# A change to a kernel

A Trainium2 kernel in raw Bass. Each change is traced through the code before it is run; then its result is given, and at the end why.

## The inputs

From the reference program:

~~~python
D_MODEL = 1024
BATCH = 1
SEQ = 256
DEPTH = 2
N_MEM = 256
EPS = 1e-6
MOBA_HEADS = 8
MOBA_HEAD_DIM = 64
MOBA_BLOCK = 256
MOBA_TOPK = 3
MOBA_Q_CHUNK = 64
A_WIDTH = MOBA_HEADS * MOBA_HEAD_DIM
POOL_WINDOWS = (2, 4, 8, 16)
POOL_GROUP = 128
POOL_WIDTH = POOL_GROUP * len(POOL_WINDOWS)
EV_IN = 3 * A_WIDTH + POOL_WIDTH
EV_MIX = A_WIDTH + POOL_WIDTH
SGU_GROUPS = 4
SGU_GROUP = 128
SGU_CHUNK = 128
SGU_WIDTH = SGU_GROUPS * SGU_GROUP
DN_HEADS = 4
DN_HEAD_DIM = 128
DN_WIDTH = DN_HEADS * DN_HEAD_DIM
DN_CONV = 4
DN_CHUNK = 64
OD_SPLITS = [2 * SGU_WIDTH, 2 * SGU_WIDTH + 3 * DN_WIDTH,
             2 * SGU_WIDTH + 4 * DN_WIDTH, 2 * SGU_WIDTH + 4 * DN_WIDTH + DN_HEADS]
OD_IN = 2 * SGU_WIDTH + 4 * DN_WIDTH + 2 * DN_HEADS
OD_MIX = SGU_WIDTH + DN_WIDTH
XATTN_HEADS = 4
XATTN_HEAD_DIM = D_MODEL // XATTN_HEADS
D_FF = 256 * ((8 * D_MODEL // 3 + 255) // 256)
FFN_CONV = 3
N_EVEN = (DEPTH + 1) // 2
N_ODD = DEPTH // 2
RET_HEADS = 4
RET_DK = 256
NSA_HD = 64
def setup_inputs(seed=0):
    out = dict(first_inputs(seed))
    for name, value in second_inputs(seed + 1).items():
        if name != "x":
            out[name + "_2"] = value
    return out
def setup_inputs(seed=0):
    import zlib
    import numpy as np
    out = dict(_drawn_inputs(seed))
    spreads = {}
    factors = {'mem_norm': 8.0,
     'norm_xattn': 8.0,
     'sgu_ln_g': 8.0,
     'sgu_ln_b': 8.0,
     'sgu_b': 6.03,
     'dn_norm_g': 6.533,
     'norm_mix_g_2': 5.153,
     'cmp_pos_k_2': 8.0,
     'cmp_pos_v_2': 8.0,
     'norm_ffn_g_2': 5.214,
     'norm_final_g_2': 5.466}
    for name, (base, spread) in spreads.items():
        noise = np.random.default_rng([zlib.crc32(name.encode()), seed]).standard_normal(out[name].shape)
        drawn = base * np.exp(spread * noise) if base else spread * noise
        out[name] = __import__('jax').numpy.asarray(drawn.astype(out[name].dtype))
    for name, factor in factors.items():
        out[name] = (out[name] * factor).astype(out[name].dtype)
    return out
~~~

## The kernel

This version passes the check below. Parts that the changes do not touch are left out, as marked.

~~~python
from contextlib import ExitStack
import math
import numpy as np
import concourse.bass as bass
from concourse import mybir
F32 = mybir.dt.float32
F32R = mybir.dt.float32r
ALU = mybir.AluOpType
ACT = mybir.ActivationFunctionType
AX = mybir.AxisListType
P = 128
SEQ = 256
TT = SEQ // P
D = 1024
KT = D // P
EPS = 1e-6
# ... lines 17 to 29 left out
CMP_LEN, CMP_STRIDE = 32, 16
N_CMP = (SEQ - CMP_LEN) // CMP_STRIDE + 1
# ... lines 32 to 38 left out
HELD = 4
# ... lines 40 to 49 left out
def constants():
# ... lines 51 to 61 left out
        for lo, hi, k0, q0 in ((0, 256, 0, 0), (256, 384, 128, 128)):
# ... lines 63 to 74 left out
    end = np.arange(N_CMP) * CMP_STRIDE + CMP_LEN - 1
# ... lines 76 to 110 left out
        self.full, self.empty = full, empty
        self.used = [0] * len(full)
        self.uses = {}
    def take(self, pe, key, b):
        n = self.used[b]
        assert key not in self.uses, key
        self.uses[key] = (b, n)
        self.used[b] += 1
        if n:
            pe.wait_ge(self.empty[b], n)
    def wait_full(self, eng, key):
        b, n = self.uses[key]
        eng.wait_ge(self.full[b], n + 1)
    def wait_emptied(self, eng, key):
        b, n = self.uses[key]
        eng.wait_ge(self.empty[b], n + 1)
class Steps:
    def __init__(self, sem, names):
        self.sem, self.names, self.marked = sem, names, 0
    def mark(self, name):
        assert self.names[self.marked % len(self.names)] == name, (name, self.names[self.marked % len(self.names)])
        self.marked += 1
        return self.sem, 1
    def after(self, name, i=0):
        return self.sem, i * len(self.names) + self.names.index(name) + 1
def build(nc, I, consts, out):
    ctx = ExitStack()
    with ctx:
# ... lines 139 to 145 left out
        x_hi = sb("x_hi", [P, KT, SEQ], F32R)
        x_lo = sb("x_lo", [P, KT, SEQ], F32R)
        w_hi = sb("w_hi", [P, HELD, PIECE], F32R)
        w_lo = sb("w_lo", [P, HELD, PIECE], F32R)
        xs = sb("xs", [P, TT, D])
        E = sb("E", [P, 4, 512])
        PT = sb("PT", [P, 2, 512])
        ident = sb("ident", [P, P])
# ... lines 154 to 170 left out
        half = sb("half", [P, 8])
        stats = sb("stats", [P, 8, 6])
        mv = sb("mv", [P, 8, 2])
        small = sb("small", [P, 24, 8])
        wba = sb("wba", [P, KT, 8])
        dn_row = sb("dn_row", [P, 2, 4])
        dn_g = sb("dn_g", [P, P])
# ... lines 178 to 199 left out
        c_level, o = at(o, 6, P)
# ... lines 201 to 223 left out
        d_gate, o = at(o, TT, 512)
        d_cv, o = at(o, 12, SEQ)
# ... lines 226 to 228 left out
        d_kd, o = at(o, 8, P)
        d_A, o = at(o, 8, P)
        d_QK, o = at(o, 8, P)
        o_inv = o
        d_B, o = at(o, 8, P)
        d_U, o = at(o, 8, P)
        d_T, o = at(o, 8, P)
        d_X, o = at(o, 8, P)
        d_state, o = at(o, 4, P)
        assert o <= REGION, o
        d_zu, o2 = at(o_inv, TT, 512)
        d_zv, o2 = at(o2, TT, 512)
        d_lng, o2 = at(o2, 512)
        d_lnb, o2 = at(o2, 512)
        d_ws, o2 = at(o2, 4, P)
        d_wsT, o2 = at(o2, 4, P)
# ... lines 245 to 284 left out
        d_vn = d_cv[:, 8:12, :].rearrange("p a b -> p (a b)").rearrange("p (e n) -> p e n", e=2)
        d_wT, d_u = d_B, d_T
        onehot = [E[:, 0, :], E[:, 1, :]]
        gain_row = xnT[:, 0:4, :].rearrange("p a b -> p (a b)")
        bank = [ctx.enter_context(nc.psum_tensor(f"bank{b}", [P, 512], F32)) for b in range(8)]
        full = [sem(f"bank_full{b}") for b in range(8)]
        empty = [sem(f"bank_empty{b}") for b in range(8)]
# ... lines 292 to 297 left out
        mixed_hi_ready = sem("mixed_hi_ready")
# ... lines 299 to 325 left out
        sgu = sem("sgu_rstd")
        sgu_stats = sem("sgu_stats")
        dn_act = sem("dn_act_steps")
        dn_dve = sem("dn_dve_steps")
        dn_pool = sem("dn_pool_steps")
# ... lines 331 to 457 left out
        def before_norm(key):
# ... lines 459 to 461 left out
            last = {"x": "mix", "f": "xo" if L < 2 else "out"}[key[1]]
# ... lines 463 to 466 left out
                return lambda k: g_both[:, k:k + 1]
            name = {"m": "norm_mix", "x": "norm_xattn", "f": "norm_ffn"}[key[1]] + ("_g_2" if L >= 2 else "")
            r0 = ROWS[name][0] + 8 * (L % 2)
            return lambda k: vecs[:, r0 + k:r0 + k + 1]
        def turned_bank(key, k):
# ... lines 472 to 482 stand in the diff
        xs_table = PT[0:NSA_HEADS, 0, 0:3 * P]
        scratch = nc.dram_tensor("distance_table", (P, NSA_HEADS, 3 * P), F32, kind="Internal").ap()
        class Head:
            def __init__(self, key, seq, ring_at, **kw):
                self.key, self.seq, self.at, self.kw = key, seq, ring_at, kw
        def causal_block1():
            out = []
            for a in range(A_HEADS):
                out.append(Head(("A", a), a, a, cross=False, n_exp=a,
                                q=lambda t, a=a: e_qT[:, a // 2, t * P:(t + 1) * P],
                                k=lambda n, a=a: e_kz[:, a, 0:n], bias=c_causal, gate=None,
                                v=lambda j, a=a: e_vz[:, j, a // 2, (a % 2) * P:(a % 2 + 1) * P],
                                half=(a // 2) % 2, first=a % 2 == 0, last=a % 2 == 1,
# ... lines 496 to 503 left out
        def nsa_heads(i):
            out = []
            for a in range(NSA_HEADS):
                for b, (kk, vv) in enumerate(((n_ks, n_vs), (n_kw, n_vw))):
                    g, par, n = a // 8, a % 2, 2 * a + b
                    out.append(Head(("N", i, n), 16 + i * 32 + n, n, cross=False, n_exp=8 + i * 32 + n,
# ... lines 510 to 514 left out
                                    half=(a // 2) % 2, first=(a % 2 == 0 and b == 0), last=(a % 2 == 1 and b == 1),
# ... lines 516 to 520 left out
        def _(pe):
            mm, tr = nc.tensor.matmul, nc.tensor.transpose
            def unit_at(name):
                return wait_landed(pe, name), 2 * (index[name] % 2)
            x_parts = (x_hi, x_lo)
# ... lines 526 to 544 left out
            def split_channel_major(name, x_hi, x_lo, key=None, second_half=None):
                b0 = 2 * (index[name] % 2)
                for p in range(PIECES):
# ... lines 548 to 554 left out
                    if p == 2 and second_half:
                        second_half()
# ... lines 557 to 559 left out
                    for k in range(4):
# ... lines 561 to 563 left out
                        stop = kh == 1 and k == 3 and (c % 2 == 1 or name not in AFTER_NORM)
                        m = mm(out_, view(w_hi)[:, k, :], x_hi[:, 4 * kh + k, :], start=start, stop=False)
                        if k == 0:
                            m.then_inc(piece_started, 1)
                        mm(out_, view(w_hi)[:, k, :], x_lo[:, 4 * kh + k, :], start=False, stop=False)
# ... lines 569 to 575 stand in the diff
                for k in range(KT):
                    if k == 2 and second_half:
                        second_half()
                    if k == 4 and after:
                        after()
# ... lines 581 to 586 stand in the diff
                        m = mm(bank[b0 + t][:, :], hi, view(w_hi), start=k == 0, stop=False)
                        if t == 0:
                            m.then_inc(piece_started, 1)
                        mm(bank[b0 + t][:, :], hi, view(w_lo), start=False, stop=False)
                        m = mm(bank[b0 + t][:, :], lo, view(w_hi), start=False, stop=k == KT - 1)
                        if k == KT - 1:
                            m.then_inc(full[b0 + t], 1)
            def rows_projection(tag, n_units, x_hi, x_lo, tiles, ready, before_last=None):
# ... lines 595 to 597 left out
                for u in range(n_units):
                    name = f"{tag}{u}"
                    ready(u)
                    for p in range(pieces(name)):
# ... lines 602 to 607 left out
                        for t in range(TT):
                            b = 2 * t + n
                            hi, lo = x_hi[:, kt, t * P:(t + 1) * P], x_lo[:, kt, t * P:(t + 1) * P]
# ... lines 611 to 633 left out
            def token_major(name, xT, c0=0, n=512, width=512, finish=True, banks=None, **kw):
                if name in SPLIT:
                    return split_token_major(name, *xT, **kw)
                s, b0 = unit_at(name)
                w = ring[:, s, 0:KT * width].rearrange("p (k n) -> p k n", k=KT)
                for t in range(TT):
                    b = banks[t] if banks else b0 + t
                    B.take(pe, (name, "t", t), b)
                    for k in range(KT):
                        m = mm(bank[b][:, 0:n], xT[:, k, t * P:(t + 1) * P], w[:, k, c0:c0 + n],
                               start=k == 0, stop=k == KT - 1)
                    m.then_inc(full[b], 1)
                if finish:
                    unit_done()
# ... lines 648 to 691 left out
            def values(hd):
# ... lines 693 to 706 left out
                first = kw["first"]
                if kw["extra"] is not None:
# ... lines 709 to 712 left out
                    first = False
# ... lines 714 to 813 left out
            for g in range(SGU_G):
                m = tr(bank[5][:, g * P:(g + 1) * P], d_ws[:, g, :], ident[:, :])
# ... lines 816 to 821 left out
            m.then_inc(full[4], 1)
            token_major("odg", x_parts)
            def token_major_heads(n, c0, b0):
                for t in range(TT):
                    B.take(pe, (n, t), b0 + t)
# ... lines 827 to 832 stand in the diff
            B.wait_emptied(pe, "wsT")
            for t in range(TT):
                B.take(pe, ("sgu", t), 6 + t)
                for g in range(SGU_G):
                    m = mm(bank[6 + t][:, g * P:(g + 1) * P], d_wsT[:, g, :], d_zv[:, t, g * P:(g + 1) * P], start=True, stop=True)
                m.then_inc(full[6 + t], 1)
            pe.wait_ge(*DA.after("silu2"))
            token_major_heads("vN", 8, 2)
            pe.wait_ge(*DV.after("squares"))
# ... lines 842 to 847 left out
            pe.wait_ge(*DV.after("g"))
# ... lines 849 to 852 left out
            for n, src, step in (("rowa", d_U, "diag_a"), ("rowb", d_T, "diag_b")):
                pe.wait_ge(*DV.after(step))
# ... lines 855 to 858 left out
            for n, c0, b0 in (("kk", 4, 0), ("kq", 0, 2)):
                for t in range(TT):
                    B.take(pe, (n, t), b0 + t)
                    for a in range(4):
                        m = mm(bank[b0 + t][:, a * P:(a + 1) * P], d_cv[:, 4 + a, t * P:(t + 1) * P],
# ... lines 864 to 875 stand in the diff
                        m = mm(bank[4 + t][:, a * P:(a + 1) * P], d_B[:, c, :], d_U[:, c, :], start=True, stop=True)
# ... lines 877 to 894 stand in the diff
                    m = mm(bank[4 + t][:, a * P:(a + 1) * P], d_kb[:, c, :], d_U[:, c, :], start=True, stop=True)
                m.then_inc(full[4 + t], 1)
                B.take(pe, ("u", t), 6 + t)
                for a in range(4):
# ... lines 899 to 941 stand in the diff
                L = 2 + i
                key, ffn_key = f"{L}m", f"{L}f"
                channel_major(f"{L}qr0", x_parts, key=key, second_half=lambda: turn_h(key, 1))
                channel_major(f"{L}qr1", x_parts)
                spread_rstd(key)
                for j in range(2):
                    channel_major(f"{L}kr{j}", x_parts)
                for j in range(4):
                    token_major(f"{L}vr{j}", x_parts)
                pe.wait_ge(rotated, i * 8 + 8)
                for a in range(RET_HEADS):
                    b = 4 + a % 2
                    B.take(pe, ("rs", L, a), b)
                    for lo, hi, k0, q0 in ((0, 256, 0, 0), (256, 384, P, P)):
# ... lines 956 to 1069 left out
        def _(sp):
# ... lines 1071 to 1093 left out
            def load_constants():
                for dst, name in ((c_pool.rearrange("p a b c -> p (a b c)"), "pool"), (c_causal, "causal"), (c_cum, "cum"),
# ... lines 1096 to 1098 left out
                    sp.dma_start(dst, consts[:, c:c + w]).then_inc(const_loads, 16)
                c = CONST["level0"][0]
                sp.dma_start(c_level.rearrange("p a b -> p (a b)"), consts[:, c:c + 6 * P]).then_inc(const_loads, 16)
                sp.dma_start(e_poolw, I["pool_w"][0].rearrange("g c d -> c g d")).then_inc(const_loads, 16)
                sp.dma_start(wba[:, :, :], I["od_w_in"][0][:, 3072:3080].rearrange("(k p) n -> p k n", p=P)).then_inc(const_loads, 16)
                sp.dma_start(dn_row[:, 0, :], I["dn_dt_bias"].broadcast_to([P, 4])).then_inc(const_loads, 16)
                sp.dma_start(dn_row[:, 1, :], I["dn_a_log"].broadcast_to([P, 4])).then_inc(const_loads, 16)
                sp.dma_start(dn_g[:, :], I["dn_norm_g"].broadcast_to([P, P])).then_inc(const_loads, 16)
                assert CONST_LOADS == 16
            for n, (name, halves) in enumerate(units):
# ... lines 1109 to 1112 left out
                for dst, src in halves:
                    sp.dma_start(dst(n % RING), src).then_inc(landed[n % RING], 16)
# ... lines 1115 to 1120 left out
        def _(pool):
            tt, ts = nc.gpsimd.tensor_tensor, nc.gpsimd.tensor_scalar
# ... lines 1123 to 1126 left out
            def reciprocal_rms(key):
                pool.wait_ge(ms_ready, RMS.index(key) + 1)
                if key == "mem":
                    tt(rstd2[:, :], ms2[:, :], half[:, 0:2], ALU.pow).then_inc(rstd_ready, 1)
# ... lines 1131 to 1134 left out
                else:
                    tt(rstd[:, :], ms[:, :], half[:, 0:2], ALU.pow).then_inc(rstd_ready, 1)
            def remainders(*names, first=0, end=None):
                for name in names:
                    for p in range(first, end or pieces(name)):
                        pool.wait_ge(w_hi_ready, first_piece[name] + (p + 1))
                        src, view = piece_of(name, index[name] % RING, p)
                        tt(view(w_lo), src, view(w_hi), ALU.subtract).then_inc(w_lo_ready, 1)
# ... lines 1143 to 1154 left out
            def ffn(L):
                remainders(f"{L}up0")
                reciprocal_rms(f"{L}f")
                remainders(*[f"{L}up{j}" for j in range(1, FF_UNITS)], *[f"{L}down{j}" for j in range(DOWN_UNITS)])
            ffn(0)
            remainders("ozu")
            reciprocal_rms("1m")
            nc.gpsimd.memset(d_xp[:, :, 0:DN_CONV - 1], 0.0)
            nc.gpsimd.memset(d_state, 0.0).then_inc(*DP.mark("zero_xp"))
            remainders("ozv", "odq", "odk")
            pool.wait_ge(*SG.after("stats"))
            ts(mv[:, 0:2, 1], mv[:, 0:2, 1], EPS, None, ALU.add)
            pool.drain()
            tt(mv[:, 0:2, 1], mv[:, 0:2, 1], half[:, 0:2], ALU.pow).then_inc(*sgu_pool.mark("rstd"))
# ... lines 1169 to 1186 stand in the diff
            for i in range(2):
                L = 2 + i
                remainders(f"{L}qr0")
                if i == 0:
                    reciprocal_rms("leave")
                    remainders(f"{L}qr1")
                    reciprocal_rms(f"{L}m")
                else:
                    reciprocal_rms(f"{L}m")
                    remainders(f"{L}qr1")
                remainders(f"{L}kr0", f"{L}kr1", f"{L}vr0")
                remainders(f"{L}vr1", f"{L}vr2", f"{L}vr3", f"{L}gr0")
                for r in range(8):
# ... lines 1200 to 1206 left out
                    tt(mv[:, r:r + 1, 1], mv[:, r:r + 1, 1], half[:, 0:1], ALU.pow).then_inc(gn_rstd, 1)
# ... lines 1208 to 1223 left out
        def _(act):
            A = nc.scalar.activation
            def copy(o, i_, **kw):
                return A(o, i_, ACT.Copy, **kw)
            def round_weights(name, first=0, end=None):
                if name not in SPLIT:
                    return
                s = wait_landed(act, name)
                for p in range(first, end or pieces(name)):
                    if first_piece[name] or p >= HELD:
                        act.wait_ge(piece_started, first_piece[name] + (p - HELD + 2))
                    src, view = piece_of(name, s, p)
                    copy(view(w_hi), src).then_inc(w_hi_ready, 1)
            def mixed_high(*name):
                for t in range(TT):
                    for q in range(2):
                        B.wait_full(act, (*name, t, q))
                        copy(x_hi[:, 4 * q:4 * q + 4, t * P:(t + 1) * P],
                             bank[4 + 2 * t + q][:, :].rearrange("p (a b) -> p a b", a=4)).then_inc(mixed_hi_ready, 1)
            def high_x(key, ks):
                z, g = NORMS.index(key), gains(key)
                for k in ks:
                    half_key, src = turned_bank(key, k)
                    B.wait_full(act, half_key)
                    copy(x_hi[:, k, :], src, scale=g(k)).then_inc(x_hi_ready, 1)
# ... lines 1249 to 1263 left out
            def exps(hd):
                kw, r = hd.kw, hd.at % 4
                if kw["cross"]:
# ... lines 1267 to 1269 left out
                    A(E[:, r, SEQ:512], bank[b][:, SEQ:512], ACT.Exp, bias=nmax[:, r, 1:2],
                      accum_out=sums[:, r, 1:2]).then_inc(empty[b], 1)
                else:
                    B.wait_emptied(act, (hd.key, "S"))
                    A(E[:, r, 0:P], E[:, r, 0:P], ACT.Exp, bias=nmax[:, r, 0:1], scale=-1.0, accum_out=sums[:, r, 0:1])
                    A(E[:, r, P:384], E[:, r, P:384], ACT.Exp, bias=nmax[:, r, 1:2], scale=-1.0,
                      accum_out=sums[:, r, 1:2]).then_inc(exp_ready, 1)
# ... lines 1277 to 1322 left out
            def ffn_conv(L):
# ... lines 1324 to 1336 left out
                for j in range(FF_UNITS):
# ... lines 1338 to 1344 left out
                    A(bank[4 + j % 2][:, :], f_y[j % 2][:, 0:2, :].rearrange("p a b -> p (a b)"), ACT.Silu).then_inc(ff_act, 1)
# ... lines 1346 to 1350 left out
            def load_block2():
                act.dma_start(gain_row, I["final_norm"].rearrange("(o n) -> o n", o=1).broadcast_to([P, D])).then_inc(gain_loads, 16)
                for dst, name in ((c_cos, "cos"), (c_sin, "sin"), (c_decay.rearrange("p a b -> p (a b)"), "decay"),
                                  (c_cmp.rearrange("p a b -> p (a b)"), "cmpmask")):
                    c, w = CONST[name]
                    act.dma_start(dst, consts[:, c:c + w]).then_inc(block2_loads, 16)
# ... lines 1357 to 1364 left out
            act.dma_start(d_lng, I["sgu_ln_g"].broadcast_to([P, 512])).then_inc(params_loaded, 16)
            act.dma_start(d_lnb, I["sgu_ln_b"].broadcast_to([P, 512])).then_inc(params_loaded, 16)
# ... lines 1367 to 1371 left out
            def silu(j):
                act.wait_ge(*DV.after(f"conv{j}"))
                v = d_cv[:, 4 * j:4 * j + 4, :]
                A(v, v, ACT.Silu).then_inc(*DA.mark(f"silu{j}"))
# ... lines 1376 to 1385 left out
            m.then_inc(*DA.mark("beta"))
            act.wait_ge(*DV.after("shifted"))
            A(small[:, 1, :], small[:, 0, :], ACT.Abs).then_inc(*DA.mark("abs"))
# ... lines 1389 to 1392 left out
            A(small[:, 3, :], small[:, 2, :], ACT.Ln, bias=1.0).then_inc(*DA.mark("softplus"))
            B.wait_full(act, "gc")
            copy(small[:, 6:8, :].rearrange("p a b -> p (a b)"), bank[5][:, 0:16])
            A(small[:, 8:10, :].rearrange("p a b -> p (a b)"), bank[5][:, 16:32], ACT.Exp).then_inc(empty[5], 1)
            B.wait_emptied(act, "ss")
            A(small[:, 10:12, :].rearrange("p a b -> p (a b)"), small[:, 20:22, :].rearrange("p a b -> p (a b)"),
              ACT.Ln).then_inc(*DA.mark("rates"))
            act.wait_ge(*DV.after("logs"))
            A(small[:, 16:19, :].rearrange("p a b -> p (a b)"), small[:, 16:19, :].rearrange("p a b -> p (a b)"),
              ACT.Exp).then_inc(*DA.mark("factors"))
            act.wait_ge(*DV.after("shift_a"))
            for c in range(8):
                m = A(d_A[:, c, :], d_A[:, c, :], ACT.Exp, bias=small[:, 14, c:c + 1], scale=-1.0)
            m.then_inc(*DA.mark("decay_a"))
            act.wait_ge(*DV.after("shift_b"))
            for c in range(8):
                m = A(d_QK[:, c, :], d_QK[:, c, :], ACT.Exp, bias=small[:, 15, c:c + 1])
            m.then_inc(*DA.mark("decay_b"))
            eye = ident[:, :].rearrange("p (o n) -> p o n", o=1).broadcast_to([P, 8, P])
            for t in range(TT):
                B.wait_full(act, ("rowa", t))
# ... lines 1414 to 1428 stand in the diff
            for i in range(2):
                L = 2 + i
                first_unit(f"{L}qr0", f"{L}m")
                for name in ("qr1", "kr0", "kr1", "vr0"):
                    round_weights(f"{L}{name}")
# ... lines 1434 to 1438 left out
                def retention_high(a):
                    for t in range(TT):
                        B.wait_full(act, ("rT", L, a, t))
                        copy(rt_hi[:, 4 * a:4 * a + 4, t * P:(t + 1) * P],
# ... lines 1443 to 1471 left out
                for t in range(TT):
                    B.wait_full(act, (f"{L}kv_c", "t", t))
                    copy(n_vw[:, t, :, 64:P], bank[4 + t][:, 0:P].rearrange("p (a b) -> p a b", a=2), scale=rstd[:, t:t + 1])
                    A(n_gate[:, t, :], bank[4 + t][:, P:P + 48], ACT.Sigmoid, scale=rstd[:, t:t + 1]).then_inc(empty[4 + t], 1)
                round_weights(f"{L}qn0", 0, HELD - 1)
                act.wait_ge(*ND.after("x", i))
                for j in range(2):
                    B.wait_full(act, ("hid", L, j))
                    A(n_hid[j], bank[6][0:2 * N_CMP, 0:256], ACT.Gelu_apprx_tanh).then_inc(empty[6], 1)
# ... lines 1481 to 1495 left out
                A(n_pc[:, :, :, 0:N_CMP].rearrange("p t a n -> p (t a) n"), n_pc[:, :, :, 0:N_CMP].rearrange("p t a n -> p (t a) n"),
                  ACT.Exp).then_inc(*NA.mark("exp"))
# ... lines 1498 to 1522 left out
            act.dma_start(gain_row, I["norm_final_g_2"].rearrange("(o n) -> o n", o=1).broadcast_to([P, D])).then_inc(gain_loads, 16)
        @block.vector
        def _(dve):
            tt, ts, stt = nc.vector.tensor_tensor, nc.vector.tensor_scalar, nc.vector.scalar_tensor_tensor
            drain = nc.vector.drain
            def spread(v, *shape):
                return v.rearrange("p (n o) -> p n o", o=1).broadcast_to([v.shape[0], v.shape[1], shape[0]])
            def two(v):
                return v.rearrange("p (a n) -> p a n", a=1).broadcast_to([v.shape[0], 2, v.shape[1]])
            def mean_square(src, dst):
# ... lines 1533 to 1541 left out
                stt(dst, h_mv[:, :, 1], EPS, dst, ALU.add, ALU.add).then_inc(ms_ready, 1)
            def add_half(key, n):
                for t, k in enumerate(before_norm(key)[n]):
# ... lines 1545 to 1547 left out
                    tt(v, bank[b][:, :], v, ALU.add).then_inc(empty[b], 1)
            def low_x(key, ks):
                z, g = NORMS.index(key), gains(key)
                for k in ks:
                    half_key, src = turned_bank(key, k)
                    dve.wait_ge(x_hi_ready, KT * z + k + 1)
                    stt(x_lo[:, k, :], src, g(k), x_hi[:, k, :], ALU.mult, ALU.subtract).then_inc(empty[4 + k % 4], 1)
# ... lines 1555 to 1570 left out
            def evacuate_split(key, where):
                B.wait_full(dve, key)
                b = B.uses[key][0]
                hi, lo = x_hi[where], x_lo[where]
                src = bank[b][:, :].rearrange("p (a b) -> p a b", a=hi.shape[1])
                nc.vector.tensor_copy(hi, src)
                drain()
                tt(lo, src, hi, ALU.subtract).then_inc(empty[b], 1)
            def split_memory():
                drain()
                for q in range(2):
                    nc.vector.tensor_copy(mem_hi[:, 4 * q:4 * q + 4, :], memT[:, 4 * q:4 * q + 4, :])
                drain()
                for q in range(2):
                    m = tt(mem_lo[:, 4 * q:4 * q + 4, :], memT[:, 4 * q:4 * q + 4, :], mem_hi[:, 4 * q:4 * q + 4, :], ALU.subtract)
                m.then_inc(mem_split, 1)
            def evacuate_turned(*name, i=0):
                for t in range(TT):
                    for q in range(2):
                        B.wait_full(dve, (*name, t, q))
                        dve.wait_ge(mixed_hi_ready, 4 * i + 2 * t + q + 1)
                        v = np.s_[:, 4 * q:4 * q + 4, t * P:(t + 1) * P]
                        tt(x_lo[v], bank[4 + 2 * t + q][:, :].rearrange("p (a b) -> p a b", a=4), x_hi[v],
                           ALU.subtract).then_inc(empty[4 + 2 * t + q], 1)
            def finish():
                for n in range(2):
                    for t in range(TT):
                        B.wait_full(dve, ("3down", t, n))
                        v = h[:, t, n * 512:(n + 1) * 512]
                        tt(v, bank[2 * t + n][:, :], v, ALU.add).then_inc(empty[2 * t + n], 1)
# ... lines 1601 to 1604 left out
                for n in range(2):
                    for t in range(TT):
                        v = h[:, t, n * 512:(n + 1) * 512]
                        stt(v, v, rstd[:, t:t + 1], gain_row[:, n * 512:(n + 1) * 512], ALU.mult, ALU.mult).then_inc(h_done, 1)
# ... lines 1609 to 1644 left out
            def evacuate(key, dst):
# ... lines 1646 to 1650 left out
                nc.vector.tensor_copy(dst, src).then_inc(empty[b], 1)
            dve.wait_ge(first_loads, FIRST_LOADS * 16)
            def evacuate_scaled(key, dst, scale=1.0):
                b = B.uses[key][0]
                B.wait_full(dve, key)
                stt(dst, bank[b][:, :].rearrange("p (a b) -> p a b", a=2), scale, two(R_b[:, :]), ALU.mult, ALU.mult).then_inc(empty[b], 1)
# ... lines 1657 to 1670 left out
            for t in range(TT):
                ts(xs[:, t, :], i_mem[:, t, :], rstd2[:, t:t + 1], None, ALU.mult).then_inc(xs_ready, 1)
# ... lines 1673 to 1801 left out
            tt(d_wsT, bank[5][:, :].rearrange("p (a b) -> p a b", a=4),
               c_upper.rearrange("p (o n) -> p o n", o=1).broadcast_to([P, 4, P]), ALU.mult).then_inc(empty[5], 1)
# ... lines 1804 to 1810 left out
            m.then_inc(*DV.mark("vn"))
            B.wait_emptied(dve, ("ozu", "t", 1))
            b0 = ROWS["sgu_b"][0]
            for t in range(TT):
                B.wait_full(dve, ("sgu", t))
# ... lines 1816 to 1819 left out
            dve.wait_ge(*DA.after("silu1"))
            tt(d_sq, d_cv[:, 0:8, :], d_cv[:, 0:8, :], ALU.mult).then_inc(*DV.mark("squares"))
# ... lines 1822 to 1824 left out
            dve.wait_ge(*DA.after("beta"))
# ... lines 1826 to 1829 left out
            nc.vector.tensor_copy(small[:, 22, 0:1], small[:, 0, 0:1]).then_inc(*DV.mark("shifted"))
            dve.wait_ge(*DA.after("softplus"))
            stt(small[:, 4, :], small[:, 0, :], 0.0, small[:, 3, :], ALU.max, ALU.add)
            drain()
            stt(pair(4), pair(4), -1.0, small[:, 19:20, 0:4].broadcast_to([P, 2, 4]), ALU.mult, ALU.mult).then_inc(*DV.mark("g"))
            B.wait_full(dve, "ss")
            ts(small[:, 20:22, :].rearrange("p a b -> p (a b)"), bank[4][:, 0:16], EPS, None, ALU.add).then_inc(empty[4], 1)
            dve.wait_ge(*DA.after("rates"))
# ... lines 1838 to 1850 left out
            nc.vector.tensor_copy(small[:, 22, 0:1], small[:, 15, 0:1]).then_inc(*DV.mark("logs"))
            eye = ident[:, :].rearrange("p (o n) -> p o n", o=1).broadcast_to([P, 8, P])
            for dst, s, step in ((d_U, 12, "diag_a"), (d_T, 13, "diag_b")):
                tt(dst, eye, spread(S(s), P), ALU.mult).then_inc(*DV.mark(step))
            for dst, n, mask, op, step in ((d_A, "rowa", c_dmask, ALU.add, "shift_a"), (d_QK, "rowb", c_dmask_t, ALU.subtract, "shift_b")):
                for t in range(TT):
                    B.wait_full(dve, (n, t))
                    tt(dst[:, 4 * t:4 * t + 4, :], bank[6 + t][:, :].rearrange("p (a b) -> p a b", a=4),
                       mask.rearrange("p (o n) -> p o n", o=1).broadcast_to([P, 4, P]), op).then_inc(empty[6 + t], 1)
                drain()
                nc.vector.tensor_copy(small[:, 22, 0:1], small[:, 15, 0:1]).then_inc(*DV.mark(step))
            dve.wait_ge(*DA.after("factors"))
            tt(S(16), S(16), S(5), ALU.mult)
            drain()
            for t in range(TT):
# ... lines 1866 to 1868 left out
                tt(d_kd[:, 4 * t:4 * t + 4, :], src, spread(small[:, 17, 4 * t:4 * t + 4], P), ALU.mult).then_inc(empty[t], 1)
                B.wait_full(dve, ("vN", t))
                tt(d_vb[:, 4 * t:4 * t + 4, :], bank[2 + t][:, :].rearrange("p (a b) -> p a b", a=4),
                   spread(small[:, 5, 4 * t:4 * t + 4], P), ALU.mult).then_inc(empty[2 + t], 1)
            dve.wait_ge(*DA.after("decay_a"))
            for t in range(TT):
                B.wait_full(dve, ("kk", t))
                for a in range(4):
                    c = 4 * t + a
                    m = stt(d_A[:, c, :], bank[t][:, a * P:(a + 1) * P], small[:, 5, c:c + 1], d_A[:, c, :], ALU.mult, ALU.mult)
                m.then_inc(empty[t], 1)
            drain()
            nc.vector.tensor_copy(small[:, 22, 0:1], small[:, 15, 0:1]).then_inc(*DV.mark("A"))
            dve.wait_ge(*DA.after("decay_b"))
            for t in range(TT):
                B.wait_full(dve, ("kq", t))
                v = d_QK[:, 4 * t:4 * t + 4, :]
                tt(v, bank[2 + t][:, :].rearrange("p (a b) -> p a b", a=4), v, ALU.mult).then_inc(empty[2 + t], 1)
# ... lines 1887 to 1944 stand in the diff
            def leave_block1():
                dve.wait_ge(rstd_ready, RMS.index("leave") + 1)
                dve.wait_ge(gain_loads, 16)
                for t in range(TT):
                    for n in range(2):
                        v = h[:, t, n * 512:(n + 1) * 512]
                        stt(v, v, rstd[:, t:t + 1], gain_row[:, n * 512:(n + 1) * 512], ALU.mult, ALU.mult)
                drain()
                mean_square(h, ms2[:, :])
            for i in range(2):
# ... lines 1955 to 1964 left out
                for r in range(8):
# ... lines 1966 to 1969 left out
                    for n, table in enumerate((R_cos, R_sin)):
                        dst = E[:, 2 * (r % 2) + n, :].rearrange("p (a b) -> p a b", a=2)
# ... lines 1972 to 1974 left out
                    dst = (r_qT if r < 4 else r_kT)[:, 2 * (r % 4):2 * (r % 4) + 2, :]
# ... lines 1976 to 1978 left out
                    tt(dst[:, 1, :], xc[:, 1, :], xsn[:, 0, :], ALU.add).then_inc(rotated, 1)
# ... lines 1980 to 1983 left out
                def retention_low(a):
                    for t in range(TT):
# ... lines 1986 to 1988 left out
                        tt(rt_lo[where], bank[4 + t][:, :].rearrange("p (a b) -> p a b", a=4), rt_hi[where],
                           ALU.subtract).then_inc(empty[4 + t], 1)
                for a in range(RET_HEADS):
# ... lines 1992 to 1997 left out
                    for t, r, b, o in tiles:
# ... lines 1999 to 2001 left out
                        ts(o, bank[b][:, :], mv[:, r, 0:1], mv[:, r, 1:2], ALU.subtract, ALU.mult).then_inc(empty[b], 1)
# ... lines 2003 to 2131 left out
~~~

## The check

Each version is built for the chip and then run in the instruction-level simulator with its race detector on. The run must end, and the outputs must be finite and agree with the reference within bounds. A version can fail by a data race, a semaphore race, a deadlock, NaN or inf, wrong values, a read of memory that it has not written, or a refusal by the build. The simulator fills memory that was never written with NaN and refuses most reads of bytes that still belong to an earlier tile.

## Change 1, to the kernel above

~~~diff
--- before.py
+++ after.py
@@ -472,11 +472,10 @@
             return (key, "hT", k), bank[4 + k % 4][:, 0:SEQ]
         B = Banks(full, empty)
         sgu_pool = Steps(sgu, ["rstd"])
-        DA = Steps(dn_act, ["silu0", "silu1", "silu2", "beta", "abs", "softplus", "rates", "factors", "decay_a", "decay_b", "eye"])
+        DA = Steps(dn_act, ["silu0", "silu1", "silu2", "beta", "abs", "softplus", "rates", "factors", "decay_a", "decay_b", "eye", "osq0", "osq1"])
         DV = Steps(dn_dve, ["conv0", "conv1", "conv2", "vn", "squares", "shifted", "g", "logs", "diag_a", "diag_b",
-                            "shift_a", "shift_b", "A", "QK"] + [f"T{v}" for v in range(6)]
-                   + [f"{s}{c}" for c in range(4) for s in ("vnew", "state")] + ["osq", "d_out"])
-        DP = Steps(dn_pool, ["zero_xp", "zero_vn", "B0", "B1", "B2", "B3", "B4", "B5", "orstd"])
+                            "shift_a", "shift_b", "A", "QK", "o0", "d_out0", "o1", "d_out1"])
+        DP = Steps(dn_pool, ["zero_xp", "zero_vn", "gate"] + [f"B{v}{t}" for v in range(6) for t in range(TT)] + ["orstd0", "orstd1"])
         SG = Steps(sgu_stats, ["stats"])
         ND = Steps(nsa_dve, ["x", "cz", "pc"])
         NA = Steps(nsa_act, ["exp"])
@@ -569,7 +568,7 @@
                         m = mm(out_, view(w_lo)[:, k, :], x_hi[:, 4 * kh + k, :], start=False, stop=stop)
                     if c % 2 and kh:
                         m.then_inc(full[b], 1)
-            def split_token_major(name, x_hi, x_lo, key=None, second_half=None, after=None):
+            def split_token_major(name, x_hi, x_lo, key=None, second_half=None, after=None, made=None):
                 b0 = 2 * (index[name] % 2)
                 for t in range(TT):
                     B.take(pe, (name, "t", t), b0 + t)
@@ -581,6 +580,8 @@
                     split_piece(name, k)
                     if key:
                         x_ready(key, k)
+                    if made:
+                        B.wait_emptied(pe, made(k))
                     view = piece_of(name, 0, k)[1]
                     for t in range(TT):
                         hi, lo = x_hi[:, k, t * P:(t + 1) * P], x_lo[:, k, t * P:(t + 1) * P]
@@ -827,6 +828,14 @@
                     for a in range(4):
                         m = tr(bank[b0 + t][:, a * P:(a + 1) * P], d_cv[:, c0 + a, t * P:(t + 1) * P], ident[:, :])
                     m.then_inc(full[b0 + t], 1)
+            def turn_dmix(k0, banks):
+                for k, b in zip((k0, k0 + 1), banks):
+                    B.take(pe, ("dmixT", k), b)
+                    for t in range(TT):
+                        if k == 0:
+                            B.wait_emptied(pe, ("sgu", t))
+                        m = tr(bank[b][:, t * P:(t + 1) * P], xs[:, t, k * P:(k + 1) * P], ident[:, :])
+                    m.then_inc(full[b], 1)
             pe.wait_ge(*DA.after("silu1"))
             token_major_heads("kN", 4, 0)
             pe.wait_ge(*DV.after("vn"))
@@ -864,12 +873,12 @@
                                d_cv[:, c0 + a, t * P:(t + 1) * P], start=True, stop=True)
                     m.then_inc(full[b0 + t], 1)
             for v in range(6):
-                pe.wait_ge(*DP.after(f"B{v}"))
-                if v:
-                    pe.wait_ge(*DV.after(f"T{v - 1}"))
-                else:
-                    pe.wait_ge(*DA.after("eye"))
-                for t in range(TT):
+                for t in range(TT):
+                    pe.wait_ge(*DP.after(f"B{v}{t}"))
+                    if v:
+                        B.wait_emptied(pe, ("YT", v - 1, t))
+                    elif t == 0:
+                        pe.wait_ge(*DA.after("eye"))
                     B.take(pe, ("X", v, t), 4 + t)
                     for a in range(4):
                         c = 4 * t + a
@@ -877,18 +886,22 @@
                     m.then_inc(full[4 + t], 1)
                 for t in range(TT):
                     B.wait_emptied(pe, ("X", v, t))
+                    if v:
+                        B.wait_emptied(pe, ("Y", v - 1, t))
+                    B.take(pe, ("YT", v, t), 0 + t)
+                    for a in range(4):
+                        c = 4 * t + a
+                        m = mm(bank[t][:, a * P:(a + 1) * P], d_T[:, c, :], d_X[:, c, :], start=True, stop=True)
+                    m.then_inc(full[t], 1)
                     B.take(pe, ("Y", v, t), 6 + t)
                     for a in range(4):
                         c = 4 * t + a
                         m = mm(bank[6 + t][:, a * P:(a + 1) * P], d_X[:, c, :], d_T[:, c, :], start=True, stop=True)
                     m.then_inc(full[6 + t], 1)
-                    B.take(pe, ("YT", v, t), 0 + t)
-                    for a in range(4):
-                        c = 4 * t + a
-                        m = mm(bank[t][:, a * P:(a + 1) * P], d_T[:, c, :], d_X[:, c, :], start=True, stop=True)
-                    m.then_inc(full[t], 1)
-            pe.wait_ge(*DV.after("T5"))
-            for t in range(TT):
+                if v in (2, 3):
+                    turn_dmix(2 * (v - 2), (2, 3))
+            for t in range(TT):
+                B.wait_emptied(pe, ("YT", 5, t))
                 B.take(pe, ("wT", t), 4 + t)
                 for a in range(4):
                     c = 4 * t + a
@@ -899,43 +912,41 @@
                     c = 4 * t + a
                     m = mm(bank[6 + t][:, a * P:(a + 1) * P], d_U[:, c, :], d_vb[:, c, :], start=True, stop=True)
                 m.then_inc(full[6 + t], 1)
-            for t in range(TT):
-                B.wait_emptied(pe, ("wT", t))
             pe.wait_ge(*DV.after("QK"))
             for c in range(4):
                 t, e = c // 2, c % 2
                 if c:
-                    pe.wait_ge(*DV.after(f"state{c - 1}"))
-                B.take(pe, ("ws", c), 0)
+                    B.wait_emptied(pe, ("kv", c - 1))
+                if e == 0:
+                    B.wait_emptied(pe, ("wT", t))
+                B.take(pe, ("ws", c), 4)
                 for a in range(4):
-                    m = mm(bank[0][:, a * P:(a + 1) * P], d_wT[:, 4 * t + a, :], d_state[:, a, :], start=True, stop=True)
-                m.then_inc(full[0], 1)
-                B.take(pe, ("o1", c), 1)
+                    m = mm(bank[4][:, a * P:(a + 1) * P], d_wT[:, 4 * t + a, :], d_state[:, a, :], start=True, stop=True)
+                m.then_inc(full[4], 1)
+                B.take(pe, ("o1", c), 5)
                 for a in range(4):
-                    m = mm(bank[1][:, a * P:(a + 1) * P], d_cv[:, a, t * P:(t + 1) * P], d_state[:, a, :], start=True, stop=True)
-                m.then_inc(full[1], 1)
-                pe.wait_ge(*DV.after(f"vnew{c}"))
-                B.take(pe, ("kv", c), 3)
+                    m = mm(bank[5][:, a * P:(a + 1) * P], d_cv[:, a, t * P:(t + 1) * P], d_state[:, a, :], start=True, stop=True)
+                m.then_inc(full[5], 1)
+                B.wait_emptied(pe, ("ws", c))
+                B.take(pe, ("kv", c), 7)
                 for a in range(4):
-                    m = mm(bank[3][:, a * P:(a + 1) * P], d_kd[:, 4 * t + a, :], d_vn[:, e, a * P:(a + 1) * P], start=True, stop=True)
-                m.then_inc(full[3], 1)
-                B.take(pe, ("o2", c), 2)
+                    m = mm(bank[7][:, a * P:(a + 1) * P], d_kd[:, 4 * t + a, :], d_vn[:, e, a * P:(a + 1) * P], start=True, stop=True)
+                m.then_inc(full[7], 1)
+                B.take(pe, ("o2", c), 6)
                 for a in range(4):
-                    m = mm(bank[2][:, a * P:(a + 1) * P], d_QK[:, 4 * t + a, :], d_vn[:, e, a * P:(a + 1) * P], start=True, stop=True)
-                m.then_inc(full[2], 1)
-            pe.wait_ge(*DV.after("d_out"))
-            for t in range(TT):
-                for q in range(2):
-                    b = 4 + 2 * t + q
-                    B.take(pe, ("dmixT", t, q), b)
-                    for k in range(4):
-                        m = tr(bank[b][:, k * P:(k + 1) * P], xs[:, t, (4 * q + k) * P:(4 * q + k + 1) * P], ident[:, :])
-                    m.then_inc(full[b], 1)
-            for t in range(TT):
-                for q in range(2):
-                    B.wait_emptied(pe, ("dmixT", t, q))
-            for j in range(2):
-                token_major(f"1mix{j}", x_parts)
+                    m = mm(bank[6][:, a * P:(a + 1) * P], d_QK[:, 4 * t + a, :], d_vn[:, e, a * P:(a + 1) * P], start=True, stop=True)
+                m.then_inc(full[6], 1)
+            def turn_d_out():
+                for t in range(TT):
+                    pe.wait_ge(*DV.after(f"d_out{t}"))
+                    for k in range(4, 8):
+                        if t == 0:
+                            B.take(pe, ("dmixT", k), k)
+                        m = tr(bank[k][:, t * P:(t + 1) * P], xs[:, t, k * P:(k + 1) * P], ident[:, :])
+                        if t:
+                            m.then_inc(full[k], 1)
+            token_major("1mix0", x_parts, after=turn_d_out, made=lambda k: ("dmixT", k))
+            token_major("1mix1", x_parts)
             cross(1)
             ffn(1, f_hi, f_lo)
             for i in range(2):
@@ -1169,18 +1180,27 @@
             remainders("odv", "odg")
             B.wait_full(pool, ("vN", 1))
             nc.gpsimd.memset(d_vn.rearrange("p e n -> p (e n)"), 0.0).then_inc(*DP.mark("zero_vn"))
+            for t in range(TT):
+                B.wait_emptied(pool, ("odg", "t", t))
+                v = d_gate[:, t, :].rearrange("p (a b) -> p a b", a=4)
+                m = tt(v, v, dn_g[:, :].rearrange("p (o n) -> p o n", o=1).broadcast_to([P, 4, P]), ALU.mult)
+            m.then_inc(*DP.mark("gate"))
             pool.wait_ge(*DV.after("A"))
             for v in range(6):
-                if v:
-                    for t in range(TT):
+                for t in range(TT):
+                    if v:
                         B.wait_full(pool, ("X", v - 1, t))
-                m = tt(d_B, d_A, c_level[:, v:v + 1, :].broadcast_to([P, 8, P]), ALU.mult)
-                m.then_inc(*DP.mark(f"B{v}"))
-            pool.wait_ge(*DV.after("osq"))
-            ts(small[:, 22, :], small[:, 22, :], 1.0 / P, EPS, ALU.mult, ALU.add)
-            pool.drain()
-            tt(small[:, 22, :], small[:, 22, :], half[:, :], ALU.pow).then_inc(*DP.mark("orstd"))
-            remainders("1mix0", "1mix1", "1xkv0", "1xkv1", "1xkv2")
+                    w = np.s_[:, 4 * t:4 * t + 4, :]
+                    tt(d_B[w], d_A[w], c_level[:, v:v + 1, :].broadcast_to([P, 4, P]), ALU.mult).then_inc(*DP.mark(f"B{v}{t}"))
+            remainders("1mix0", end=HELD)
+            for t in range(TT):
+                pool.wait_ge(*DA.after(f"osq{t}"))
+                w = np.s_[:, 22, 4 * t:4 * t + 4]
+                ts(small[w], small[w], 1.0 / P, EPS, ALU.mult, ALU.add)
+                pool.drain()
+                tt(small[w], small[w], half[:, 0:4], ALU.pow).then_inc(*DP.mark(f"orstd{t}"))
+            remainders("1mix0", first=HELD)
+            remainders("1mix1", "1xkv0", "1xkv1", "1xkv2")
             reciprocal_rms("1x")
             remainders("1xkv3", "1xq0", "1xq1", "1xo0", "1xo1")
             ffn(1)
@@ -1414,15 +1434,28 @@
                 B.wait_full(act, ("rowb", t))
             copy(d_U, eye)
             copy(d_T, eye).then_inc(*DA.mark("eye"))
+            def high_dmix(ks):
+                for k in ks:
+                    B.wait_full(act, ("dmixT", k))
+                    b = B.uses[("dmixT", k)][0]
+                    copy(x_hi[:, k, :], bank[b][:, 0:SEQ]).then_inc(mixed_hi_ready, 1)
             for v in range(6):
                 for t in range(TT):
                     evacuate(("X", v, t), d_X[:, 4 * t:4 * t + 4, :])
+                if v in (3, 4):
+                    high_dmix((2 * (v - 3), 2 * (v - 3) + 1))
             for t in range(TT):
                 evacuate(("wT", t), d_wT[:, 4 * t:4 * t + 4, :])
                 evacuate(("u", t), d_u[:, 4 * t:4 * t + 4, :])
-            round_weights("1mix0", 0, HELD - 1)
-            mixed_high("dmixT")
-            round_weights("1mix0", HELD - 1)
+            round_weights("1mix0", 0, HELD)
+            for t in range(TT):
+                act.wait_ge(*DV.after(f"o{t}"))
+                for a in range(4):
+                    m = A(d_A[:, 4 * t + a, :], xs[:, t, 512 + a * P:512 + (a + 1) * P], ACT.Square, accum_out=small[:, 22, 4 * t + a:4 * t + a + 1])
+                m.then_inc(*DA.mark(f"osq{t}"))
+            round_weights("1mix0", HELD, HELD + 1)
+            high_dmix(range(4, 8))
+            round_weights("1mix0", HELD + 1)
             round_weights("1mix1")
             cross(1)
             ffn_conv(1)
@@ -1887,58 +1920,54 @@
             drain()
             nc.vector.tensor_copy(small[:, 22, 0:1], small[:, 15, 0:1]).then_inc(*DV.mark("QK"))
             dve.wait_ge(*DA.after("eye"))
+            def low_dmix(ks):
+                for k in ks:
+                    b = B.uses[("dmixT", k)][0]
+                    dve.wait_ge(mixed_hi_ready, k + 1)
+                    tt(x_lo[:, k, :], bank[b][:, 0:SEQ], x_hi[:, k, :], ALU.subtract).then_inc(empty[b], 1)
             for v in range(6):
                 for t in range(TT):
-                    B.wait_full(dve, ("Y", v, t))
-                    B.wait_full(dve, ("YT", v, t))
-                    for dst, b in ((d_T, 6 + t), (d_U, t)):
+                    for n, dst, b in (("YT", d_U, t), ("Y", d_T, 6 + t)):
+                        B.wait_full(dve, (n, v, t))
                         w = dst[:, 4 * t:4 * t + 4, :]
                         tt(w, w, bank[b][:, :].rearrange("p (a b) -> p a b", a=4), ALU.subtract).then_inc(empty[b], 1)
-                drain()
-                nc.vector.tensor_copy(small[:, 22, 0:1], small[:, 15, 0:1]).then_inc(*DV.mark(f"T{v}"))
+                if v in (3, 4):
+                    low_dmix((2 * (v - 3), 2 * (v - 3) + 1))
+                drain()
             dve.wait_ge(*DP.after("zero_vn"))
-            for t in range(TT):
-                B.wait_emptied(dve, ("u", t))
+            dve.wait_ge(*DP.after("gate"))
+            def d_out(t):
+                dve.wait_ge(*DP.after(f"orstd{t}"))
+                for a in range(4):
+                    o = xs[:, t, 512 + a * P:512 + (a + 1) * P]
+                    m = stt(o, o, small[:, 22, 4 * t + a:4 * t + a + 1], d_gate[:, t, a * P:(a + 1) * P], ALU.mult, ALU.mult)
+                m.then_inc(*DV.mark(f"d_out{t}"))
             for c in range(4):
                 t, e = c // 2, c % 2
                 lo, hi = 64 * e, 64 * e + 64
+                B.wait_emptied(dve, ("u", t))
                 B.wait_full(dve, ("ws", c))
-                tt(d_vn[lo:hi, e, :], d_u[lo:hi, 4 * t:4 * t + 4, :].rearrange("p a b -> p (a b)"), bank[0][lo:hi, :],
-                   ALU.subtract).then_inc(empty[0], 1)
-                drain()
-                nc.vector.tensor_copy(small[:, 22, 0:1], small[:, 15, 0:1]).then_inc(*DV.mark(f"vnew{c}"))
+                tt(d_vn[lo:hi, e, :], d_u[lo:hi, 4 * t:4 * t + 4, :].rearrange("p a b -> p (a b)"), bank[4][lo:hi, :],
+                   ALU.subtract).then_inc(empty[4], 1)
+                B.wait_full(dve, ("kv", c))
+                for a in range(4):
+                    m = stt(d_state[:, a, :], d_state[:, a, :], small[:, 8 + e, 4 * t + a:4 * t + a + 1], bank[7][:, a * P:(a + 1) * P],
+                            ALU.mult, ALU.add)
+                m.then_inc(empty[7], 1)
                 B.wait_full(dve, ("o1", c))
-                tt(d_state, d_state, spread(small[:, 8 + e, 4 * t:4 * t + 4], P), ALU.mult)
                 o = xs[lo:hi, t, 512:1024]
-                tt(o.rearrange("p (a b) -> p a b", a=4), bank[1][lo:hi, :].rearrange("p (a b) -> p a b", a=4),
-                   spread(small[lo:hi, 18, 4 * t:4 * t + 4], P), ALU.mult).then_inc(empty[1], 1)
-                drain()
-                B.wait_full(dve, ("kv", c))
-                tt(d_state, bank[3][:, :].rearrange("p (a b) -> p a b", a=4), d_state, ALU.add).then_inc(empty[3], 1)
-                drain()
-                nc.vector.tensor_copy(small[:, 22, 0:1], small[:, 15, 0:1]).then_inc(*DV.mark(f"state{c}"))
+                tt(o.rearrange("p (a b) -> p a b", a=4), bank[5][lo:hi, :].rearrange("p (a b) -> p a b", a=4),
+                   spread(small[lo:hi, 18, 4 * t:4 * t + 4], P), ALU.mult).then_inc(empty[5], 1)
+                drain()
                 B.wait_full(dve, ("o2", c))
-                tt(o, bank[2][lo:hi, :], o, ALU.add).then_inc(empty[2], 1)
-            drain()
-            for t in range(TT):
-                tt(d_A[:, 4 * t:4 * t + 4, :].rearrange("p a b -> p (a b)"), xs[:, t, 512:1024], xs[:, t, 512:1024], ALU.mult)
-            drain()
-            nc.vector.tensor_reduce(small[:, 22, :], d_A, AX.X, ALU.add).then_inc(*DV.mark("osq"))
-            gain = dn_g[:, :].rearrange("p (o n) -> p o n", o=1).broadcast_to([P, 4, P])
-            dve.wait_ge(*DP.after("orstd"))
-            for t in range(TT):
-                B.wait_emptied(dve, ("odg", "t", t))
-                o = xs[:, t, 512:1024].rearrange("p (a b) -> p a b", a=4)
-                tt(o, o, spread(small[:, 22, 4 * t:4 * t + 4], P), ALU.mult)
-            drain()
-            for t in range(TT):
-                o = xs[:, t, 512:1024].rearrange("p (a b) -> p a b", a=4)
-                tt(o, o, gain, ALU.mult)
-            drain()
-            for t in range(TT):
-                m = tt(xs[:, t, 512:1024], xs[:, t, 512:1024], d_gate[:, t, :], ALU.mult)
-            m.then_inc(*DV.mark("d_out"))
-            evacuate_turned("dmixT")
+                tt(o, bank[6][lo:hi, :], o, ALU.add).then_inc(empty[6], 1)
+                drain()
+                if e:
+                    nc.vector.tensor_copy(small[:, 23, 4 + t:5 + t], small[:, 23, 2:3]).then_inc(*DV.mark(f"o{t}"))
+                if c == 2:
+                    d_out(0)
+            d_out(1)
+            low_dmix(range(4, 8))
             split_memory()
             cross(1)
             ffn_conv(1)
~~~

### Trace

**Step 1. Hunks in order.**
- Step lists: `DA` gains `osq0`, `osq1`. `DV` loses `T*`, `vnew*`, `state*`, `osq`, `d_out`, and gains `o0, d_out0, o1, d_out1`. `DP` gains `gate`, per-half `B{v}{t}`, `orstd0/1`.
- `split_token_major`: new `made` hook, one `wait_emptied` per k.
- PE `turn_dmix`: xs columns transposed to banks 2 and 3 under keys `("dmixT", k)`.
- PE inverse loop: per-t waits, YT (banks 0, 1) before Y (banks 6, 7), `turn_dmix` after v=2 and v=3.
- PE recurrence: ws/o1/o2/kv move to banks 4/5/6/7. `turn_d_out` runs inside `1mix0` at k=4.
- Pool: gate times gain, half-wise `d_B`, `remainders("1mix0", end=HELD)`, `orstd{t}`, the rest of the remainders.
- ACT: `high_dmix`, `round_weights("1mix0", 0, HELD)`, Square into `d_A` with sums in `small[:, 22]`, more rounding.
- DVE: `low_dmix`, reordered subtractions, new recurrence, `d_out(0)` inside c=2, `d_out(1)` after the loop.

**Step 2. Do the marks match the lists?**
DVE marks `o0` at c=1, `d_out0` at c=2, `o1` at c=3, and `d_out1` after the loop; this is the list order. Pool marks `zero_vn`, `gate`, B00, B01, B10 ... B51, orstd0, orstd1, also in order. ACT marks `eye`, osq0, osq1. `Steps.mark` raises no assertion.

**Step 3. The inverse loop.**
v=0: PE waits B00 and `eye`, takes bank 4 for X(0,0), then waits B01 and takes bank 5. ACT copies into `d_X`. PE issues YT(0,0) in bank 0 and Y(0,0) in bank 6. DVE rewrites `d_U` from YT and `d_T` from Y.
Could `d_T` change under YT? DVE writes `d_T` only after `full[6 + t]` for Y. The Trainium skill's TensorE page says matmuls complete in program order, so YT has read it.
v=3: X(3,t) needs `("YT", 2, t)` emptied, and YT(3,t) needs `("Y", 2, t)` emptied. Both come from DVE's trip v=2.
v=5: no later X follows; wT waits for `("YT", 5, t)` and u takes bank 6 + t behind Y(5,t). `d_u` aliases `d_T`, and that `take` orders its overwrite. Pool rewrites a half of `d_B` only after X(v-1,t) is full. The loop holds.

**Step 4. Early transposes.**
After v=2, PE fills banks 2 and 3 with k=0, 1. After v=3 it needs them empty. ACT copies k=0, 1 after X(3,·), and DVE empties them after its v=3 subtractions; both follow matmuls that PE has issued before this second turn. k=2, 3 go the same way at v=4. No cycle here. Whether `empty` for `("sgu", t)` rides on the last write of xs columns 0:512 stands in left-out lines.

**Step 5. Recurrence, c=0 and c=1.**
c=0: ws in bank 4 waits for wT(0) emptied; o1 in bank 5 waits for wT(1) emptied. DVE writes `d_vn` and empties bank 4. PE issues kv in bank 7 and o2 in bank 6. DVE updates `d_state` from bank 7, one PSUM input only, which is legal. It then does o1, drains, and does o2. The drain at the end of the trip separates this `d_state` write from c=1's read. c=1 ends with the mark `o0`.

**Step 6. What must ACT do before `osq0`?**
After the wT/u evacuations its order is `round_weights("1mix0", 0, HELD)`, then `act.wait_ge(*DV.after(f"o{t}"))` and the Squares. With HELD = 4 the pieces are p = 0, 1, 2, 3. `round_weights` has:
`if first_piece[name] or p >= HELD: act.wait_ge(piece_started, first_piece[name] + (p - HELD + 2))`.
`1mix0` comes after many split units, so F = `first_piece["1mix0"]` is nonzero. The waits are:
- p=0: F - 2
- p=1: F - 1
- p=2: F
- p=3: F + 1

**Step 7. When does `piece_started` reach F + 1?**
It rises once per piece, at the first matmul of that piece. Counts up to F belong to earlier units; this matches `w_hi_ready` being awaited at `first_piece[name] + (p + 1)`. F + 1 is therefore the t=0 matmul of piece k=0 of `1mix0` itself. `1mix0` receives the pair `x_parts`, which the non-split path could not index with `xT[:, k, ...]`, so the split path is the one taken. PE issues that matmul only in `token_major("1mix0", ...)`, after its whole `for c in range(4)` loop. The removed code rounded only `0, HELD - 1` before its next dependent work, so it stopped at the wait for F.

**Step 8. Can PE finish its loop without `osq0`?**
At c=3 PE waits for `("kv", 2)` emptied. DVE does that in trip c=2 before `d_out(0)`, so ws(3) and o1(3) are issued. PE then meets `B.wait_emptied(pe, ("ws", c))` with c=3. DVE empties ws(3) in trip c=3, and `if c == 2: d_out(0)` stands before that trip on the same in-order engine.
`d_out(0)` opens with `dve.wait_ge(*DP.after("orstd0"))`. Pool marks `orstd0` only after `pool.wait_ge(*DA.after("osq0"))`. ACT marks `osq0` only after rounding p=3.
The cycle is: ACT (`piece_started` ≥ F+1) → PE (ws(3) emptied) → DVE (`orstd0`) → Pool (`osq0`) → ACT.

**Step 9. Is there a second way out of the cycle?**
Pool does not even reach its `osq0` wait: `remainders("1mix0", end=HELD)` needs `w_hi_ready` at F + 4, and that is p=3's rounding. This is another edge of the same stall. No other engine increments `piece_started` for these pieces, and every wait involved is unconditional, so timing cannot avoid the cycle.

**Step 10. Remaining places.**
`high_dmix` adds 8 increments to `mixed_hi_ready` where `mixed_high` added 4. Any later `evacuate_turned(..., i=1)` would wait from 5 and pass early, which would be a race. Such calls stand in left-out lines, and the run would not get that far. `small[:, 23, 2:3]` is read at `o0`, and its writer is left out. The `made` lookups are safe at build time, since k=0..3 are taken earlier and k=4..7 are taken by `after` at k=4.

**Step 11. Weighing.**
The four-engine cycle of steps 6 to 8 is closed by printed lines on every schedule. The `mixed_hi_ready` count is later and depends on unseen calls; the row-23 read is only open. The forecast is that the run stops with ACT at piece 3 of `1mix0`, PE at ws(3), DVE at `orstd0`, and Pool at `w_hi_ready`.

Verdict before the run: it deadlocks (chance of passing: 3 in 100).

### Result

The version deadlocked.

~~~text
DeadlockException: Deadlock detected!
simulate(): machine quiescent with 23 timeline(s) still parked — deadlock:
  core 0 I-14747: parked on SemWait { wait: SyncWait { sync_type: semaphore, id: 120, ant_name: Some("w_lo_ready"), wait_mode: sem_ge_imm, wait_value: Some(300), wait_reg: None }, receive_overhead_ns: 0 }
  core 0 I-15766: parked on SemWait { wait: SyncWait { sync_type: semaphore, id: 119, ant_name: Some("w_hi_ready"), wait_mode: sem_ge_imm, wait_value: Some(296), wait_reg: None }, receive_overhead_ns: 35 }
  core 0 I-18681: parked on SemWait { wait: SyncWait { sync_type: semaphore, id: 121, ant_name: Some("piece_started"), wait_mode: sem_ge_imm, wait_value: Some(293), wait_reg: None }, receive_overhead_ns: 8 }
[cut]
~~~

## Trying a fix

Steps 6 to 9 found it. ACT's piece_started 293 is F + 1 with F = 292; Pool's w_hi_ready 296 is F + 4, piece 3 of `1mix0`. The w_lo_ready 300 line is likely SP's; the rest is cut. Step 10's eight `mixed_hi_ready` increments also return to four.

~~~diff
--- before.py
+++ after.py
@@ -1193,5 +1193,5 @@
                     w = np.s_[:, 4 * t:4 * t + 4, :]
                     tt(d_B[w], d_A[w], c_level[:, v:v + 1, :].broadcast_to([P, 4, P]), ALU.mult).then_inc(*DP.mark(f"B{v}{t}"))
-            remainders("1mix0", end=HELD)
+            remainders("1mix0", end=HELD - 1)
             for t in range(TT):
                 pool.wait_ge(*DA.after(f"osq{t}"))
@@ -1200,5 +1200,5 @@
                 pool.drain()
                 tt(small[w], small[w], half[:, 0:4], ALU.pow).then_inc(*DP.mark(f"orstd{t}"))
-            remainders("1mix0", first=HELD)
+            remainders("1mix0", first=HELD - 1)
             remainders("1mix1", "1xkv0", "1xkv1", "1xkv2")
             reciprocal_rms("1x")
@@ -1439,5 +1439,7 @@
                     B.wait_full(act, ("dmixT", k))
                     b = B.uses[("dmixT", k)][0]
-                    copy(x_hi[:, k, :], bank[b][:, 0:SEQ]).then_inc(mixed_hi_ready, 1)
+                    m = copy(x_hi[:, k, :], bank[b][:, 0:SEQ])
+                    if k % 2:
+                        m.then_inc(mixed_hi_ready, 1)
             for v in range(6):
                 for t in range(TT):
@@ -1448,5 +1450,5 @@
                 evacuate(("wT", t), d_wT[:, 4 * t:4 * t + 4, :])
                 evacuate(("u", t), d_u[:, 4 * t:4 * t + 4, :])
-            round_weights("1mix0", 0, HELD)
+            round_weights("1mix0", 0, HELD - 1)
             for t in range(TT):
                 act.wait_ge(*DV.after(f"o{t}"))
@@ -1454,5 +1456,5 @@
                     m = A(d_A[:, 4 * t + a, :], xs[:, t, 512 + a * P:512 + (a + 1) * P], ACT.Square, accum_out=small[:, 22, 4 * t + a:4 * t + a + 1])
                 m.then_inc(*DA.mark(f"osq{t}"))
-            round_weights("1mix0", HELD, HELD + 1)
+            round_weights("1mix0", HELD - 1, HELD + 1)
             high_dmix(range(4, 8))
             round_weights("1mix0", HELD + 1)
@@ -1924,5 +1926,5 @@
                 for k in ks:
                     b = B.uses[("dmixT", k)][0]
-                    dve.wait_ge(mixed_hi_ready, k + 1)
+                    dve.wait_ge(mixed_hi_ready, k // 2 + 1)
                     tt(x_lo[:, k, :], bank[b][:, 0:SEQ], x_hi[:, k, :], ALU.subtract).then_inc(empty[b], 1)
             for v in range(6):
~~~

ACT now waits only for F before the Squares, and Pool needs only pieces 0 to 2 before `orstd0` and `orstd1`, so PE can leave the recurrence and start `1mix0`. Piece 3 then follows F + 1. Counting `mixed_hi_ready` once per pair keeps the old total of four for left-out waits. The risk is a race that the stall hid, in the recurrence or behind `1mix0`; the printed waits show none. Chance of passing: 83 in 100.

The patched version passed the check.

The patched version passes, so the stall is gone; it was not run on a chip. The patch cures the fault and keeps the change, giving up piece 3's rounding and remainder ahead of the statistics. The `mixed_hi_ready` hunks were never tested alone, so the need for them is not proven; keeping the old total of four rests on left-out waits. `4 * i + 2 * t + q + 1` in `evacuate_turned` is another place to mend that count.

## Why change 1 failed

The deciding rule is in `round_weights`: from p = HELD - 1 on, a piece of `1mix0` waits for a `piece_started` count that only `1mix0`'s own matmuls supply. Work that PE's recurrence needs may not queue behind it. Before the change ACT stopped at `HELD - 1`, and Pool marked `orstd` before any `1mix0` remainders. The Trainium skill's page on debugging hangs lists unsatisfiable semaphore waits as a cause, so a chip would likely hang too (not run).

The trace in hindsight. Steps 6 to 8 decided the case and hold; step 9's added edge through `remainders("1mix0", end=HELD)` holds too, and is why Pool's bounds had to move with ACT's.

Step 10's possible second fault, eight `mixed_hi_ready` increments where four stood, is absent from the patched version, which counts once per pair. That the longer count would have raced was not run, and the later calls are unseen.

Steps 4 and 10 left the order of `("sgu", t)` and the writer of `small[:, 23, 2:3]` to left-out lines. The passing run raised no objection there in the simulator.

To carry over. When a weight-staging prefetch on an in-order engine is lengthened ahead of work that other engines await, compute the buffer-reuse wait of its last piece, and check that the matmul supplying that count does not depend on the work queued behind the prefetch, on every engine that stages the pieces.
